# A change to a kernel

A Trainium2 kernel in Tile for eight cores. Each change is traced through the code before it is run; then its result is given, and at the end why.

## The reference

~~~python
import math
import jax
import jax.numpy as jnp
from jax import lax
import numpy as np
D_MODEL = 1024
BATCH = 1
SEQ = 256
DEPTH = 1
D_MIX = D_MODEL
CONV_WIDTH = D_MIX // 2
CONV_GROUPS = 8
CONV_K = 3
GLA_WIDTH = D_MIX - CONV_WIDTH
GLA_HEADS = 4
GLA_DV = GLA_WIDTH // GLA_HEADS
GLA_DK = GLA_DV // 2
GLA_RANK = 16
GLA_NORMALIZER = 16.0
GLA_CHUNK = 64
N_EXPERTS = 32
TOP_K = 4
D_FF = D_MODEL
SWIGLU_LIMIT = 7.0
SWIGLU_ALPHA = 1.702
MOE_BLOCK = 256
RMS_EPS = 1e-5
D_IN = 3 * CONV_WIDTH + 2 * GLA_HEADS * GLA_DK + 2 * GLA_WIDTH + GLA_RANK
kernel_name = "hybrid_conv_gla_moe_block"
def rmsnorm(x, g):
    xf = x.astype(jnp.float32)
    y = xf * lax.rsqrt(jnp.mean(xf * xf, axis=-1, keepdims=True) + RMS_EPS)
    return (y * g.astype(jnp.float32)).astype(x.dtype)
def gla_chunked(q, k, v, log_a):
    bsz, nh, s, dk = q.shape
    dv = v.shape[-1]
    n = s // GLA_CHUNK
    q = q.reshape(bsz, nh, n, GLA_CHUNK, dk)
    k = k.reshape(bsz, nh, n, GLA_CHUNK, dk)
    v = v.reshape(bsz, nh, n, GLA_CHUNK, dv)
    b = jnp.cumsum(log_a.reshape(bsz, nh, n, GLA_CHUNK, dk), axis=3)
    b_last = b[..., -1:, :]
    q_dec = q * jnp.exp(b)
    k_dec = k * jnp.exp(-b)
    mask = jnp.tril(jnp.ones((GLA_CHUNK, GLA_CHUNK), dtype=bool))
    scores = jnp.where(mask, jnp.einsum('bhncd,bhnjd->bhncj', q_dec, k_dec), 0.0)
    o_intra = jnp.einsum('bhncj,bhnjv->bhncv', scores, v)
    kv = jnp.einsum('bhncd,bhncv->bhndv', k * jnp.exp(b_last - b), v)
    decay = jnp.exp(b_last[..., 0, :])
    def step(state, inp):
        dec, kv_n = inp
        return dec[..., None] * state + kv_n, state
    init = jnp.zeros((bsz, nh, dk, dv), q.dtype)
    _, s_before = lax.scan(step, init, (jnp.moveaxis(decay, 2, 0), jnp.moveaxis(kv, 2, 0)))
    s_before = jnp.moveaxis(s_before, 0, 2)
    o_inter = jnp.einsum('bhncd,bhndv->bhncv', q_dec, s_before)
    return (o_intra + o_inter).reshape(bsz, nh, s, dv)
def hybrid_mixer(h, w_in, conv_w, w_gk_up, b_gk_up, gla_norm_g, w_out):
    bsz, s, _ = h.shape
    sizes = [CONV_WIDTH, CONV_WIDTH, CONV_WIDTH, GLA_HEADS * GLA_DK, GLA_HEADS * GLA_DK,
             GLA_WIDTH, GLA_WIDTH, GLA_RANK]
    splits = [int(v) for v in np.cumsum(sizes)[:-1]]
    proj = h @ w_in
    u_h, gate_b, gate_c, q, k, v, g_out, gk_low = jnp.split(proj, splits, axis=-1)
    u = gate_c * u_h
    u_pad = jnp.pad(u, ((0, 0), (CONV_K - 1, 0), (0, 0)))
    conv = conv_w[0] * u_pad[:, 0:s]
    for i in range(1, CONV_K):
        conv = conv + conv_w[i] * u_pad[:, i:i + s]
    y_conv = gate_b * conv
    gk = gk_low @ w_gk_up + b_gk_up
    log_a = jax.nn.log_sigmoid(gk.astype(jnp.float32)) / GLA_NORMALIZER
    def heads(t, d):
        return t.astype(jnp.float32).reshape(bsz, s, GLA_HEADS, d).transpose(0, 2, 1, 3)
    o = gla_chunked(heads(q, GLA_DK) * (GLA_DK ** -0.5), heads(k, GLA_DK),
                    heads(v, GLA_DV), heads(log_a, GLA_DK))
    o = rmsnorm(o, gla_norm_g)
    o = o.transpose(0, 2, 1, 3).reshape(bsz, s, GLA_WIDTH).astype(h.dtype)
    y_gla = o * jax.nn.silu(g_out)
    return jnp.concatenate([y_conv, y_gla], axis=-1) @ w_out
def moe(h, w_router, b_router, w_gate_up, b_gate_up, w_down, b_down):
    bsz, s, d = h.shape
    t = bsz * s
    xf = h.reshape(t, d)
    logits = (xf @ w_router + b_router).astype(jnp.float32)
    top_v, top_i = lax.top_k(logits, TOP_K)
    gates = jax.nn.softmax(top_v, axis=-1).astype(h.dtype)
    tk = t * TOP_K
    e_flat = top_i.reshape(tk).astype(jnp.int32)
    tok_flat = jnp.repeat(jnp.arange(t, dtype=jnp.int32), TOP_K)
    gate_flat = gates.reshape(tk)
    counts = jnp.zeros((N_EXPERTS,), jnp.int32).at[e_flat].add(1)
    padded = ((counts + MOE_BLOCK - 1) // MOE_BLOCK) * MOE_BLOCK
    pad_end = jnp.cumsum(padded)
    pad_start = pad_end - padded
    grp_start = jnp.cumsum(counts) - counts
    order = jnp.argsort(e_flat, stable=True)
    e_sorted = e_flat[order]
    dest = pad_start[e_sorted] + (jnp.arange(tk, dtype=jnp.int32) - grp_start[e_sorted])
    n_rows = (-(-tk // MOE_BLOCK)) * MOE_BLOCK + N_EXPERTS * MOE_BLOCK
    n_blocks = n_rows // MOE_BLOCK
    row_tok = jnp.full((n_rows,), t, jnp.int32).at[dest].set(tok_flat[order])
    row_gate = jnp.zeros((n_rows,), h.dtype).at[dest].set(gate_flat[order])
    block_expert = jnp.minimum(
        jnp.searchsorted(pad_end, jnp.arange(n_blocks, dtype=jnp.int32) * MOE_BLOCK, side='right'),
        N_EXPERTS - 1).astype(jnp.int32)
    x_pad = jnp.concatenate([xf, jnp.zeros((1, d), xf.dtype)], axis=0)
    x_blocks = x_pad[row_tok].reshape(n_blocks, MOE_BLOCK, d)
    def expert_block(args):
        xb, eid = args
        gu = xb @ w_gate_up[eid] + b_gate_up[eid]
        gate = jnp.minimum(gu[:, :D_FF], SWIGLU_LIMIT)
        up = jnp.clip(gu[:, D_FF:], -SWIGLU_LIMIT, SWIGLU_LIMIT)
        glu = gate * jax.nn.sigmoid(gate * SWIGLU_ALPHA)
        return ((up + 1.0) * glu) @ w_down[eid] + b_down[eid]
    out = lax.map(expert_block, (x_blocks, block_expert)).reshape(n_rows, d)
    y = jnp.zeros((t + 1, d), h.dtype).at[row_tok].add(out * row_gate[:, None])[:t]
    return y.reshape(bsz, s, d)
def setup_float32(seed: int = 0) -> dict:
    key = jax.random.key(0)
    ks = jax.random.split(key, 17)
    f32 = jnp.float32
    def nrm(k, shape, scale):
        return jax.random.normal(k, shape, f32) * scale
    return {
        "x": nrm(ks[0], (BATCH, SEQ, D_MODEL), 1.0),
        "norm_mix_g": 1.0 + nrm(ks[1], (DEPTH, D_MODEL), 0.02),
        "w_in": nrm(ks[2], (DEPTH, D_MODEL, D_IN), D_MODEL ** -0.5),
        "conv_w": nrm(ks[3], (DEPTH, CONV_K, CONV_WIDTH), CONV_K ** -0.5),
        "w_gk_up": nrm(ks[4], (DEPTH, GLA_RANK, GLA_HEADS * GLA_DK), GLA_RANK ** -0.5),
        "b_gk_up": nrm(ks[5], (DEPTH, GLA_HEADS * GLA_DK), 0.1),
        "gla_norm_g": 1.0 + nrm(ks[6], (DEPTH, GLA_DV), 0.02),
        "w_out": nrm(ks[7], (DEPTH, D_MIX, D_MODEL), D_MIX ** -0.5),
        "norm_ffn_g": 1.0 + nrm(ks[8], (DEPTH, D_MODEL), 0.02),
        "w_router": nrm(ks[9], (DEPTH, D_MODEL, N_EXPERTS), D_MODEL ** -0.5),
        "b_router": nrm(ks[10], (DEPTH, N_EXPERTS), 0.01),
        "w_gate_up": nrm(ks[11], (DEPTH, N_EXPERTS, D_MODEL, 2 * D_FF), D_MODEL ** -0.5),
        "b_gate_up": nrm(ks[12], (DEPTH, N_EXPERTS, 2 * D_FF), 0.02),
        "w_down": nrm(ks[13], (DEPTH, N_EXPERTS, D_FF, D_MODEL), D_FF ** -0.5),
        "b_down": nrm(ks[14], (DEPTH, N_EXPERTS, D_MODEL), 0.02),
        "norm_final_g": 1.0 + nrm(ks[15], (D_MODEL,), 0.02),
    }
def reference_float32(x, norm_mix_g, w_in, conv_w, w_gk_up, b_gk_up, gla_norm_g, w_out,
              norm_ffn_g, w_router, b_router, w_gate_up, b_gate_up, w_down, b_down,
              norm_final_g):
    for l in range(DEPTH):
        h = rmsnorm(x, norm_mix_g[l])
        x = x + hybrid_mixer(h, w_in[l], conv_w[l], w_gk_up[l], b_gk_up[l],
                             gla_norm_g[l], w_out[l])
        h = rmsnorm(x, norm_ffn_g[l])
        x = x + moe(h, w_router[l], b_router[l], w_gate_up[l], b_gate_up[l],
                    w_down[l], b_down[l])
    return rmsnorm(x, norm_final_g)
_drawn_inputs = setup_float32
def setup_float32(seed=0):
    import zlib
    import numpy as np
    out = dict(_drawn_inputs(seed))
    spreads = {}
    factors = {'gla_norm_g': 3.248,
     'b_router': 2.917,
     'b_gate_up': 6.225,
     'b_down': 7.204,
     'norm_final_g': 2.868}
    for name, (base, spread) in spreads.items():
        noise = np.random.default_rng([zlib.crc32(name.encode()), seed]).standard_normal(out[name].shape)
        drawn = base * np.exp(spread * noise) if base else spread * noise
        out[name] = jnp.asarray(drawn.astype(out[name].dtype))
    for name, factor in factors.items():
        out[name] = (out[name] * factor).astype(out[name].dtype)
    return out
def setup_inputs():
    return {k: jnp.asarray(v).astype(jnp.bfloat16) for k, v in setup_float32(0).items()}
def reference(**inputs):
    out = reference_float32(**{k: v.astype(jnp.float32) for k, v in inputs.items()})
    return jax.tree.map(lambda v: v.astype(jnp.bfloat16), out)
~~~

## The kernel

This version passes the check below. Lines that stand in the diff are not repeated here, as marked.

~~~python
# ... lines 1 to 5 stand in the diff
ALU = mybir.AluOpType
ACT = mybir.ActivationFunctionType
AX = mybir.AxisListType
EPS = 1e-5
GROUPS = [list(range(8))]
C = 64
def input_shard_spec():
    r8 = ("core_a", "core_b", "hbm")
    return {
        "conv_w": (None, None, r8),
        "w_gk_up": (None, None, ("core_a", "core_b")),
        "b_gk_up": (None, ("core_a", "core_b")),
        "gla_norm_g": (None, "hbm"),
        "w_gate_up": (None, r8, None, None),
        "b_gate_up": (None, r8, None),
        "w_down": (None, r8, None, None),
        "b_down": (None, r8, None),
    }
def kernel(tc, ins, outs):
# ... lines 25 to 30 stand in the diff
    x_d = ins["x"][0]
    out_d = outs[0][0]
    def dep(a, b):
# ... lines 34 to 70 stand in the diff
        xown = T("xown", [32, 1024], BF)
# ... lines 72 to 88 stand in the diff
            d = nc.sync.dma_start(out=out, in_=in_)
            if len(stream) >= 3:
                dep(d, stream[-3])
# ... lines 92 to 122 stand in the diff
        mc16 = T("mc16", [128, 128])
        G.tensor_scalar(mc16[:], mc[:], 1.0 / 16, None, ALU.mult)
        ms16 = T("ms16", [128, 128])
        G.affine_select(out=ms16[:], in_=ones_f[:], pattern=[[-1, 128]], compare_op=ALU.is_gt, fill=0.0, base=0, channel_multiplier=1)
# ... lines 127 to 133 stand in the diff
        io_s = T("io_s", [128, C])
        G.iota(io_s[:], pattern=[[1, C]], base=0, channel_multiplier=0, allow_small_or_imprecise_dtypes=True)
        ek_f = T("ek_f", [128, 16])
        V.tensor_reduce(ek_f[:], ident_f[:].rearrange("k (r m) -> k m r", r=8), axis=AX.X, op=ALU.add)
        ej = T("ej", [128, 2, 32], BF)
# ... lines 139 to 178 stand in the diff
                PE.matmul(p[0:m, :], wi[:, dt, c0:c0 + m], hT[:, dt, :], start=dt == 0, stop=dt == 7)
            return p
# ... lines 181 to 187 stand in the diff
        for j in range(2):
            PE.matmul(gg_ps[:, j, :], gkl[0:17, j * 128:(j + 1) * 128], wup[:], start=True, stop=True)
        la_a = T("la_a", [128, 2, 64])
        S.activation(la_a[:], gg_ps[:], ACT.Abs)
        la_m = T("la_m", [128, 2, 64])
        V.tensor_scalar(la_m[:], gg_ps[:], 0.0, None, ALU.min)
        S.activation(la_a[:], la_a[:], ACT.Exp, scale=-1.0)
        S.activation(la_a[:], la_a[:], ACT.Ln, bias=1.0)
        la = T("la", [128, 2, 128])
# ... lines 197 to 252 stand in the diff
            intra.append(PE.matmul(o_ps[:, j * 128:(j + 1) * 128], vt[:, j, :], sT[:, j, :], start=j == 0, stop=False, skip_group_check=True))
# ... lines 254 to 288 stand in the diff
                p = ps([128, 512])
# ... lines 290 to 296 stand in the diff
                cc.wait_inc(sem, inc, acquire=[dst])
            def ag(dst, src, sem):
# ... lines 299 to 305 stand in the diff
                cs = slice(h * 512, (h + 1) * 512)
                PE.matmul(p[:], ident[0:32, 0:32], xown[:, cs], start=True, stop=False)
                for j in range(2):
                    PE.matmul(p[:], ej[:, j, :], rx[:, j, cs], start=False, stop=j == 1)
                S.activation(junk[0:32, cs], p[:], ACT.Square, accum_out=ss2[:, h:h + 1])
                V.tensor_copy(x1[:, cs], p[:])
            r2 = T("r2", [32, 1])
            V.tensor_tensor(r2[:], ss2[:, 0:1], ss2[:, 1:2], ALU.add)
            V.tensor_scalar(r2[:], r2[:], 1.0 / 1024, EPS, ALU.mult, ALU.add)
            G.tensor_tensor(r2[:], r2[:], mhalf[:], ALU.pow)
            hx = T("hx", [32, 1056], BF)
            wrg = T("wrg", [128, 8, 32])
            for dt in range(8):
                G.tensor_scalar(wrg[:, dt, :], wr_b[:, dt, :], vecT[:, 8 + dt:9 + dt], None, ALU.mult)
            x1t_ps = ps([128, 8, 32])
            for dt in range(8):
                PE.transpose(x1t_ps[:, dt, :], x1[:, dt * 128:(dt + 1) * 128], ident_f[0:32, 0:32])
            x1t = T("x1t", [128, 8, 32])
            S.copy(x1t[:], x1t_ps[:])
            V.scalar_tensor_tensor(hx[:, 0:1024], x1[:], r2[:], gffb[:], ALU.mult, ALU.mult)
            lg_ps = ps([32, 32])
            for dt in range(8):
                PE.matmul(lg_ps[:], x1t[:, dt, :], wrg[:, dt, :], start=dt == 0, stop=dt == 7)
            lg = T("lg", [32, 32])
            V.scalar_tensor_tensor(lg[:], lg_ps[:], r2[:], brb[:], ALU.mult, ALU.add)
            mx, mi = T("mx", [32, 8]), T("mi", [32, 8], U32)
            V.max(mx[:], lg[:])
            V.max_index(mi[:], mx[:], lg[:])
            mif = T("mif", [32, 4])
            V.tensor_copy(mif[:], mi[:, 0:4])
            nm = T("nm", [32, 1])
            V.tensor_scalar(nm[:], mx[:, 0:1], -1.0, None, ALU.mult)
            ex, es = T("ex", [32, 4]), T("es", [32, 1])
            S.activation(ex[:], mx[:, 0:4], ACT.Exp, bias=nm[:], accum_out=es[:])
            V.reciprocal(es[:], es[:])
            V.tensor_scalar(ex[:], ex[:], es[:], None, ALU.mult)
            eq = T("eq", [32, 4, 32])
            V.tensor_tensor(eq[:], io_s[0:32, 0:32].unsqueeze(1).to_broadcast([32, 4, 32]), mif[:].unsqueeze(2).to_broadcast([32, 4, 32]), ALU.is_equal)
            V.tensor_tensor(eq[:], eq[:], ex[:].unsqueeze(2).to_broadcast([32, 4, 32]), ALU.mult)
            gsum = T("gsum", [32, 32])
            V.tensor_reduce(gsum[:], eq[:].rearrange("p k e -> p e k"), axis=AX.X, op=ALU.add)
            V.tensor_copy(hx[:, 1024:1056], gsum[:])
            ag(hall[:], hx[:], cc.sems[1])
            gf = T("gf", [128, 2, 4])
            V.tensor_copy(gf[:], hall[:, :, bass.ds(1024 + 4 * pid_v, 4)])
            mk = T("mk", [128, 2, 4], BF)
# ... lines 352 to 358 stand in the diff
            V.tensor_tensor(po[:], po[:], pos_ps[:], ALU.add)
            sel = T("sel", [128, 2, 4, C], BF)
            selg = T("selg", [128, 2, 4, C], BF)
            for j in range(2):
# ... lines 363 to 376 stand in the diff
                for j in range(2):
                    PE.transpose(p[:, st, j * 128:(j + 1) * 128], selg[:, j, 2 * st:2 * st + 2].rearrange("p e s -> p (e s)"), ident[:])
            V.tensor_copy(selT[:], p[:])
# ... lines 380 to 385 stand in the diff
                    PE.matmul(o, bgu[:, ft * 128:(ft + 1) * 128], ind[:, e, :], start=ft % 8 == 0, stop=False, skip_group_check=True)
# ... lines 387 to 393 stand in the diff
                V.tensor_scalar(um, up[:], 7.0, -7.0, ALU.min, ALU.max)
                V.scalar_tensor_tensor(um, um, 1.0, gm, ALU.add, ALU.mult)
# ... lines 396 to 402 stand in the diff
                do = wk.tile([128, 2, 256], BF, name="do")
                for st in range(2):
                    p = ps([128, 256])
                    for h in range(2):
                        e = 2 * st + h
# ... lines 408 to 414 stand in the diff
                    p = ps([128, 256])
                    for st in range(2):
                        PE.matmul(p[:], selT[:, st, j * 128:(j + 1) * 128], do[:, st, :], start=st == 0, stop=st == 1)
# ... lines 418 to 432 stand in the diff
~~~

## The check

Each version is built for the chip and then run in the instruction-level simulator with its race detector on. The run must end, and the outputs must be finite and agree with the reference within bounds. A version can fail by a data race, a semaphore race, a deadlock, NaN or inf, wrong values, a read of memory that it has not written, or a refusal by the build. The simulator fills memory that was never written with NaN and refuses most reads of bytes that still belong to an earlier tile. Tile gives a tile its slot at its first write; tiles of one tag take their slots in the order in which the code first writes them, while other ready work may be reordered; a deadlock over slots is found when the kernel is built.

## Change 1, to the kernel above

~~~diff
--- before.py
+++ after.py
@@ -1,5 +1,6 @@
 from concourse import mybir
 import concourse.bass as bass
+FH = mybir.dt.float16
 BF = mybir.dt.bfloat16
 F32 = mybir.dt.float32
 U32 = mybir.dt.uint32
@@ -25,6 +26,7 @@
     nc = tc.nc
     V, S, PE, G = nc.vector, nc.scalar, nc.tensor, nc.gpsimd
     pid = nc.sync.partition_id()
+    pid_a = nc.scalar.partition_id()
     pid_v = nc.vector.partition_id()
     head = pid // 2
     other = pid + 1 - 2 * (pid % 2)
@@ -34,37 +36,51 @@
         tc.add_manual_dep(a.ins, b.ins.name, mybir.DependencyInfo(mybir.DependencyClass.Sync, mybir.DependencyReason.DATA), reason="pace")
     def order(a, b):
         tc.add_manual_dep(a.ins, b.ins.name, mybir.DependencyInfo(mybir.DependencyClass.NoSync, mybir.DependencyReason.DATA), reason="order")
-    with tc.sbuf_pool(name="sb", bufs=1) as sb, tc.sbuf_pool(name="wgu", bufs=7) as wgup, \
+    with tc.sbuf_pool(name="sb", bufs=1) as sb, tc.sbuf_pool(name="wgu", bufs=28) as wgup, \
          tc.sbuf_pool(name="wk", bufs=2) as wk, tc.psum_pool(name="ps", bufs=8) as psp:
         def T(name, shape, dt=F32, tag=None):
             return sb.tile(shape, dt, name=name, tag=tag or name)
         def ps(shape, dt=F32):
             return psp.tile(shape, dt, name="ps", tag="ps")
+        S.preload_act_table_set("natural_log_exp_and_others")
+        ones_b = T("ones_b", [128, 512], BF)
+        V.memset(ones_b[:], 1.0)
+        ones_f = T("ones_f", [128, 128])
+        G.memset(ones_f[:], 1.0)
+        ident_f = T("ident_f", [128, 128])
+        G.affine_select(out=ident_f[:], in_=ones_f[:], pattern=[[-1, 128]], compare_op=ALU.is_equal, fill=0.0, base=0, channel_multiplier=1)
+        identh = T("identh", [128, 128], FH)
+        V.tensor_copy(identh[:], ident_f[:])
+        ident = T("ident", [128, 128], BF)
+        V.tensor_copy(ident[:], ident_f[:])
+        epst = T("epst", [128, 1])
+        V.memset(epst[:], EPS)
         x_sb = T("x_sb", [128, 2, 1024], BF, "s0")
-        for j in range(2):
-            nc.sync.dma_start(out=x_sb[:, j, :], in_=x_d[j * 128:(j + 1) * 128, :])
-        vec = T("vec", [32, 128], BF)
-        V.memset(vec[:], 0.0)
-        S.dma_start(out=vec[0:8, :], in_=ins["norm_mix_g"][0].rearrange("(a p) -> a p", p=128))
-        S.dma_start(out=vec[8:16, :], in_=ins["norm_ffn_g"][0].rearrange("(a p) -> a p", p=128))
-        S.dma_start(out=vec[16:19, 0:64], in_=ins["conv_w"][0])
-        S.dma_start(out=vec[19:20, 64:128], in_=ins["gla_norm_g"][:, :])
-        wup_b = T("wup_b", [17, 64], BF)
-        S.dma_start(out=wup_b[0:16, :], in_=ins["w_gk_up"][0])
-        S.dma_start(out=wup_b[16:17, :], in_=ins["b_gk_up"][:, :])
+        vecA = T("vecA", [8, 128], BF)
+        nc.sync.dma_start(out=x_sb[:, 0, :], in_=x_d[0:128, :])
+        S.dma_start(out=x_sb[:, 1, :], in_=x_d[128:256, :])
+        S.dma_start(out=vecA[:], in_=ins["norm_mix_g"][0].rearrange("(a p) -> a p", p=128))
         wi = T("wi", [128, 8, 528], BF, "s2")
         wv = ins["w_in"][0].rearrange("(a p) c -> p a c", p=128)
-        def ldw(dst, n, off):
-            return nc.sync.dma_start(out=wi[:, :, dst:dst + n], in_=wv[:, :, bass.ds(off, n)])
-        nc.sync.dma_start(out=wi[:, :, 512:528], in_=wv[:, :, 3072:3088])
-        ldw(192, 64, 1792 + 64 * head)
-        ldw(64, 64, 1536 + 64 * head)
-        ldw(256, 64, 2048 + 64 * other)
-        ldw(320, 64, 2048 + 64 * pid)
-        ldw(448, 64, 2560 + 64 * pid)
-        ldw(0, 64, 64 * pid)
-        ldw(384, 64, 1024 + 64 * pid)
-        ldw(128, 64, 512 + 64 * pid)
+        def ldw(eng, dst, n, off):
+            return eng.dma_start(out=wi[:, :, dst:dst + n], in_=wv[:, :, off if isinstance(off, slice) else bass.ds(off, n)])
+        ldw(S, 512, 16, slice(3072, 3088))
+        ldw(nc.sync, 192, 64, 1792 + 64 * head)
+        ldw(nc.sync, 256, 64, 2048 + 64 * other)
+        ldw(nc.sync, 320, 64, 2048 + 64 * pid)
+        ldw(S, 64, 64, 1536 + 64 * (pid_a // 2))
+        ldw(S, 0, 64, 64 * pid_a)
+        ldw(nc.sync, 128, 64, 512 + 64 * pid)
+        ldw(nc.sync, 384, 64, 1024 + 64 * pid)
+        ldw(nc.sync, 448, 64, 2560 + 64 * pid)
+        wup_b = T("wup_b", [17, 64], BF)
+        G.dma_start(out=wup_b[0:16, :], in_=ins["w_gk_up"][0])
+        G.dma_start(out=wup_b[16:17, :], in_=ins["b_gk_up"][:, :])
+        vecB = T("vecB", [32, 128], BF)
+        G.memset(vecB[:], 0.0)
+        G.dma_start(out=vecB[8:16, :], in_=ins["norm_ffn_g"][0].rearrange("(a p) -> a p", p=128))
+        G.dma_start(out=vecB[16:19, 0:64], in_=ins["conv_w"][0])
+        G.dma_start(out=vecB[19:20, 64:128], in_=ins["gla_norm_g"][:, :])
         wo = T("wo", [128, 1024], BF)
         nc.sync.dma_start(out=wo[0:64, :], in_=ins["w_out"][0][bass.ds(64 * pid, 64), :])
         nc.sync.dma_start(out=wo[64:128, :], in_=ins["w_out"][0][bass.ds(512 + 64 * pid, 64), :])
@@ -72,17 +88,17 @@
         nc.sync.dma_start(out=xown[0:16, :], in_=x_d[bass.ds(16 * pid, 16), :])
         nc.sync.dma_start(out=xown[16:32, :], in_=x_d[bass.ds(128 + 16 * pid, 16), :])
         wr_b = T("wr_b", [128, 8, 32], BF)
-        S.dma_start(out=wr_b[:], in_=ins["w_router"][0].rearrange("(a p) c -> p a c", p=128))
+        nc.sync.dma_start(out=wr_b[:], in_=ins["w_router"][0].rearrange("(a p) c -> p a c", p=128))
         brb = T("brb", [32, 32], BF)
-        S.dma_start(out=brb[:], in_=ins["b_router"][:, :].to_broadcast([32, 32]))
         gffb = T("gffb", [32, 1024], BF, "s4")
-        S.dma_start(out=gffb[:], in_=ins["norm_ffn_g"][:, :].to_broadcast([32, 1024]))
         bgu = T("bgu", [128, 2048], BF)
         G.memset(bgu[:], 0.0)
-        S.dma_start(out=bgu[0:4, :], in_=ins["b_gate_up"][0])
         bd = T("bd", [128, 1024], BF)
         G.memset(bd[:], 0.0)
-        S.dma_start(out=bd[0:4, :], in_=ins["b_down"][0])
+        G.dma_start(out=brb[:], in_=ins["b_router"][:, :].to_broadcast([32, 32]))
+        G.dma_start(out=gffb[:], in_=ins["norm_ffn_g"][:, :].to_broadcast([32, 1024]))
+        G.dma_start(out=bgu[0:4, :], in_=ins["b_gate_up"][0])
+        G.dma_start(out=bd[0:4, :], in_=ins["b_down"][0])
         wgu, wd = [], []
         stream = []
         def wload(out, in_):
@@ -92,31 +108,20 @@
             stream.append(d)
         for e in range(4):
             src = ins["w_gate_up"][0, e].rearrange("(a p) c -> p a c", p=128)
-            hv = []
-            for h in range(2):
-                t = wgup.tile([128, 4, 2048], BF, name="wt", tag="wt")
-                for dt in range(4):
-                    wload(t[:, dt, :], src[:, 4 * h + dt, :])
-                hv.append(t)
-            wgu.append(hv)
+            wgu.append([])
+            for dt in range(8):
+                t = wgup.tile([128, 2048], BF, name="wt", tag="wt")
+                wload(t[:], src[:, dt, :])
+                wgu[e].append(t)
         for c in range(4):
-            t = wgup.tile([128, 4, 8, 256], BF, name="wt", tag="wt")
+            wd.append([])
             for e in range(4):
                 src = ins["w_down"][0, e].rearrange("(a p) c -> p a c", p=128)
-                wload(t[:, e], src[:, :, c * 256:(c + 1) * 256])
-            wd.append(t)
-        ones_f = T("ones_f", [128, 128])
-        V.memset(ones_f[:], 1.0)
-        ones_b = T("ones_b", [128, 128], BF)
-        V.memset(ones_b[:], 1.0)
+                t = wgup.tile([128, 8, 256], BF, name="wt", tag="wt")
+                wload(t[:], src[:, :, c * 256:(c + 1) * 256])
+                wd[c].append(t)
         mhalf = T("mhalf", [32, 1])
         V.memset(mhalf[:], -0.5)
-        epst = T("epst", [128, 1])
-        V.memset(epst[:], EPS)
-        ident_f = T("ident_f", [128, 128])
-        G.affine_select(out=ident_f[:], in_=ones_f[:], pattern=[[-1, 128]], compare_op=ALU.is_equal, fill=0.0, base=0, channel_multiplier=1)
-        ident = T("ident", [128, 128], BF)
-        V.tensor_copy(ident[:], ident_f[:])
         mc = T("mc", [128, 128])
         G.affine_select(out=mc[:], in_=ones_f[:], pattern=[[1, 128]], compare_op=ALU.is_ge, fill=0.0, base=0, channel_multiplier=-1)
         G.memset(mc[0:64, 64:128], 0.0)
@@ -127,7 +132,7 @@
         G.memset(ms16[64:128, 0:64], 0.0)
         G.tensor_scalar(ms16[:], ms16[:], 1.0 / 16, None, ALU.mult)
         lp = T("lp", [128, 128], BF)
-        G.affine_select(out=lp[:], in_=ones_b[:], pattern=[[1, 128]], compare_op=ALU.is_gt, fill=0.0, base=0, channel_multiplier=-1)
+        G.affine_select(out=lp[:], in_=ones_b[:, 0:128], pattern=[[1, 128]], compare_op=ALU.is_gt, fill=0.0, base=0, channel_multiplier=-1)
         ind = T("ind", [128, 4, C], BF)
         G.memset(ind[:], 1.0)
         G.affine_select(out=ind[:], in_=ind[:], pattern=[[-1, 4], [0, C]], compare_op=ALU.is_equal, fill=0.0, base=0, channel_multiplier=1)
@@ -139,40 +144,50 @@
         G.memset(ej[:], 0.0)
         for j in range(2):
             V.tensor_copy(ej[:, j, 16 * j:16 * j + 16], ek_f[:])
+        def warm(n, after=None):
+            t = ps([128, 512])
+            for _ in range(n):
+                m = PE.matmul(t[:], ones_b[:, 0:128], ones_b[:], start=True, stop=True)
+                if after is not None:
+                    order(m, after)
+                after = m
+            return after
+        wm = warm(20)
         ss = T("ss", [128, 2])
         junk = T("junk", [128, 1024], BF)
         junk2 = T("junk2", [128, 1024], BF, "s3")
         S.activation(junk[:], x_sb[:, 0, :], ACT.Square, accum_out=ss[:, 0:1])
         V.scalar_tensor_tensor(junk2[:], x_sb[:, 1, :], 1.0, x_sb[:, 1, :], ALU.mult, ALU.mult, accum_out=ss[:, 1:2])
         rstd = T("rstd", [128, 2])
+        xn = T("xn", [128, 2, 1024], FH, "s1b")
         S.activation(rstd[:], ss[:], ACT.Ln, scale=1.0 / 1024, bias=epst[:])
         S.activation(rstd[:], rstd[:], ACT.Exp, scale=-0.5)
-        rb_ps = ps([128, 256])
-        diag = T("diag", [128, 2, 128])
-        for j in range(2):
-            V.tensor_scalar(diag[:, j, :], ident_f[:], rstd[:, j:j + 1], None, ALU.mult)
-            PE.matmul(rb_ps[:, j * 128:(j + 1) * 128], ones_f[:], diag[:, j, :], start=True, stop=True)
-        rb = T("rb", [128, 256])
-        S.copy(rb[:], rb_ps[:])
+        for j in range(2):
+            V.tensor_scalar(xn[:, j, :], x_sb[:, j, :], rstd[:, j:j + 1], None, ALU.mult)
+        va_ps = ps([128, 8], BF)
+        PE.transpose(va_ps[:], vecA[:], ident[0:8, 0:8])
+        gmix = T("gmix", [128, 8])
+        V.tensor_copy(gmix[:], va_ps[:])
+        hT = T("hT", [128, 8, 256], FH, "s1")
+        last = None
+        for q in range(4):
+            xt_ps = ps([128, 2, 256], FH)
+            for k in range(2):
+                dt = 2 * q + k
+                for j in range(2):
+                    last = PE.transpose(xt_ps[:, k, j * 128:(j + 1) * 128], xn[:, j, dt * 128:(dt + 1) * 128], identh[:])
+                if k == 0:
+                    V.tensor_scalar(hT[:, dt, :], xt_ps[:, k, :], gmix[:, dt:dt + 1], None, ALU.mult)
+                else:
+                    S.activation(hT[:, dt, :], xt_ps[:, k, :], ACT.Copy, scale=gmix[:, dt:dt + 1])
         vec_ps = ps([128, 32], BF)
-        PE.transpose(vec_ps[:], vec[:], ident[0:32, 0:32])
+        PE.transpose(vec_ps[:], vecB[:], ident[0:32, 0:32])
         vecT = T("vecT", [128, 32])
         V.tensor_copy(vecT[:], vec_ps[:])
         mxw = T("mxw", [128, 12, 256], F32, "mx")
         mxn = iter(range(12))
         def M():
             return mxw[:, next(mxn), :]
-        hT = T("hT", [128, 8, 256], BF, "s1")
-        for half in range(2):
-            xt_ps = ps([128, 4, 256], BF)
-            for q in range(4):
-                dt = half * 4 + q
-                for j in range(2):
-                    PE.transpose(xt_ps[:, q, j * 128:(j + 1) * 128], x_sb[:, j, dt * 128:(dt + 1) * 128], ident[:])
-                if half == 0:
-                    V.tensor_scalar(hT[:, dt, :], xt_ps[:, q, :], vecT[:, dt:dt + 1], None, ALU.mult)
-                else:
-                    S.activation(hT[:, dt, :], xt_ps[:, q, :], ACT.Copy, scale=vecT[:, dt:dt + 1])
         def proj(c0, m):
             p = ps([128, 256])
             for dt in range(8):
@@ -181,7 +196,7 @@
         gk_ps = proj(512, 16)
         gkl = T("gkl", [32, 256])
         V.memset(gkl[:], 1.0)
-        V.tensor_tensor(gkl[0:16, :], gk_ps[0:16, :], rb[0:16, :], ALU.mult)
+        V.tensor_copy(gkl[0:16, :], gk_ps[0:16, :])
         wup = T("wup", [17, 64])
         V.tensor_copy(wup[:], wup_b[:])
         gg_ps = ps([128, 2, 64])
@@ -197,56 +212,52 @@
         G.memset(la[:], 0.0)
         V.tensor_tensor(la[:, :, 64:128], la_m[:], la_a[:], ALU.subtract)
         kt = T("kt", [128, 2, 64])
-        vt = T("vt", [128, 2, 128], BF)
+        vt = T("vt", [128, 2, 128])
         for j in range(2):
             p = ps([128, 192])
             for dt in range(8):
                 PE.matmul(p[:], hT[:, dt, j * 128:(j + 1) * 128], wi[:, dt, 192:384], start=dt == 0, stop=dt == 7)
-            S.activation(kt[:, j, :], p[:, 0:64], ACT.Copy, scale=rstd[:, j:j + 1])
-            S.activation(vt[:, j, :], p[:, 64:192], ACT.Copy, scale=rstd[:, j:j + 1])
-        e1, e2, e3 = M(), M(), M()
-        for c0, e in ((0, e1), (128, e2), (384, e3)):
-            p = proj(c0, 128)
-            V.tensor_tensor(e, p[:], rb[:], ALU.mult)
+            S.copy(kt[:, j, :], p[:, 0:64])
+            V.tensor_copy(vt[:, j, :], p[:, 64:192])
         bT_ps = ps([128, 256])
         br_ps = ps([128, 2, 64])
         for j in range(2):
             PE.matmul(bT_ps[:, j * 128:(j + 1) * 128], la[:, j, :], mc16[:], start=True, stop=True)
             PE.matmul(br_ps[:, j, :], ms16[:], la[:, j, 64:128], start=True, stop=True)
         eb, enb, er = M(), M(), T("er", [128, 2, 64])
+        S.activation(er[:], br_ps[:], ACT.Exp)
         S.activation(eb, bT_ps[:], ACT.Exp)
         S.activation(enb, bT_ps[:], ACT.Exp, scale=-1.0)
-        S.activation(er[:], br_ps[:], ACT.Exp)
-        qd, kd = T("qd", [128, 256], BF), T("kd", [128, 256], BF)
-        G.memset(qd[:], 0.0)
-        G.memset(kd[:], 0.0)
-        V.scalar_tensor_tensor(qd[64:128, :], e1[64:128, :], 0.125, eb[64:128, :], ALU.mult, ALU.mult)
-        V.tensor_tensor(kd[64:128, :], e2[64:128, :], enb[64:128, :], ALU.mult)
-        kx = T("kx", [128, 2, 2, 128], BF)
+        kx = T("kx", [128, 2, 2, 128], F32, "hx")
         G.memset(kx[:], 0.0)
         for c in range(2):
             r = slice(64 * c, 64 * c + 64)
-            V.tensor_tensor(kx[r, :, c, 64:128], kt[r], er[r], ALU.mult)
-        sT = T("sT", [128, 2, 128], BF)
+            G.tensor_tensor(kx[r, :, c, 64:128], kt[r], er[r], ALU.mult)
+        p1 = proj(0, 128)
+        p2 = proj(128, 128)
+        hi, lo = slice(64, 128), slice(0, 64)
+        qd, kd = T("qd", [128, 256], F32, "selg"), T("kd", [128, 256], F32, "sel")
+        G.memset(qd[:], 0.0)
+        G.memset(kd[:], 0.0)
+        V.scalar_tensor_tensor(qd[hi, :], p1[hi, :], 0.125, eb[hi, :], ALU.mult, ALU.mult)
+        V.tensor_tensor(kd[hi, :], p2[hi, :], enb[hi, :], ALU.mult)
+        kv_ps = [ps([128, 128]) for _ in range(3)]
+        for n in range(3):
+            PE.matmul(kv_ps[n][:], kx[:, n // 2, n % 2, :], vt[:, n // 2, :], start=True, stop=True)
+        sT = T("sT", [128, 2, 128], F32, "selT")
         for j in range(2):
             p = ps([128, 128])
             cs = slice(j * 128, (j + 1) * 128)
             PE.matmul(p[:], kd[:, cs], qd[:, cs], start=True, stop=True)
             V.tensor_tensor(sT[:, j, :], p[:], mc[:], ALU.mult)
-        st_f = None
-        st_b = []
+        st = []
         for n in range(3):
-            p = ps([128, 128])
-            PE.matmul(p[:], kx[:, n // 2, n % 2, :], vt[:, n // 2, :], start=True, stop=True)
             f = T(f"st_f{n}", [128, 128])
             if n == 0:
-                V.tensor_copy(f[:], p[:])
+                S.copy(f[:], kv_ps[n][:])
             else:
-                V.scalar_tensor_tensor(f[:], st_f[:], eb[:, 64 * n + 63:64 * n + 64], p[:], ALU.mult, ALU.add)
-            b = T(f"st_b{n}", [128, 128], BF)
-            G.tensor_copy(b[:], f[:])
-            st_f = f
-            st_b.append(b)
+                V.scalar_tensor_tensor(f[:], st[-1][:], eb[:, 64 * n + 63:64 * n + 64], kv_ps[n][:], ALU.mult, ALU.add)
+            st.append(f)
         o_ps = ps([128, 256])
         intra = []
         for j in range(2):
@@ -254,35 +265,36 @@
         order(intra[1], intra[0])
         for n in range(1, 4):
             cs = slice(64 * n, 64 * n + 64)
-            order(PE.matmul(o_ps[:, cs], st_b[n - 1][:], qd[:, cs], start=False, stop=True, skip_group_check=True), intra[n // 2])
+            order(PE.matmul(o_ps[:, cs], st[n - 1][:], qd[:, cs], start=False, stop=True, skip_group_check=True), intra[n // 2])
         o2 = T("o2", [128, 256], BF)
         S.activation(o2[:], o_ps[:], ACT.Square)
         so_ps = ps([128, 256])
-        PE.matmul(so_ps[:], ones_b[:], o2[:], start=True, stop=True)
+        PE.matmul(so_ps[:], ones_b[:, 0:128], o2[:], start=True, stop=True)
         ro = M()
-        S.activation(ro, so_ps[:], ACT.Ln, scale=1.0 / 128, bias=epst[:])
-        S.activation(ro, ro, ACT.Exp, scale=-0.5)
-        hi = slice(64, 128)
+        S.activation(ro[hi], so_ps[hi, :], ACT.Ln, scale=1.0 / 128, bias=epst[hi])
+        S.activation(ro[hi], ro[hi], ACT.Exp, scale=-0.5)
+        p3 = proj(384, 128)
         gs, gd = M(), M()
-        S.activation(gd[hi], e3[hi], ACT.Exp, scale=-1.0)
-        V.tensor_scalar(gd[hi], gd[hi], 1.0, None, ALU.add)
-        V.reciprocal(gd[hi], gd[hi])
-        V.scalar_tensor_tensor(gs[hi], e3[hi], vecT[hi, 19:20], gd[hi], ALU.mult, ALU.mult)
-        yT = T("yT", [128, 256], BF)
-        V.tensor_tensor(gs[hi], gs[hi], ro[hi], ALU.mult)
-        V.tensor_tensor(yT[hi], o_ps[hi], gs[hi], ALU.mult)
-        lo = slice(0, 64)
-        uc, cv = T("uc", [64, 258]), M()[0:64, :]
+        V.tensor_scalar(gd[hi], p3[hi, :], -1.0, 80.0, ALU.mult, ALU.min)
+        S.activation(gd[hi], gd[hi], ACT.Exp)
+        S.activation(gd[hi], gd[hi], ACT.Ln, bias=1.0)
+        S.activation(gd[hi], gd[hi], ACT.Exp, scale=-1.0)
+        V.scalar_tensor_tensor(gs[hi], p3[hi, :], vecT[hi, 19:20], gd[hi], ALU.mult, ALU.mult)
+        yT = T("yT", [128, 256], FH)
+        V.tensor_tensor(gs[hi], gs[hi], o_ps[hi, :], ALU.mult)
+        V.tensor_tensor(yT[hi], gs[hi], ro[hi], ALU.mult)
+        uc, cv, ug = T("uc", [64, 258]), M()[0:64, :], M()[0:64, :]
         G.memset(uc[:, 0:2], 0.0)
-        G.tensor_tensor(uc[:, 2:258], e1[lo], e3[lo], ALU.mult)
+        S.copy(ug, p1[lo, :])
+        V.tensor_tensor(uc[:, 2:258], ug, p3[lo, :], ALU.mult)
         G.tensor_scalar(cv, uc[:, 0:256], vecT[lo, 16:17], None, ALU.mult)
         V.scalar_tensor_tensor(cv, uc[:, 1:257], vecT[lo, 17:18], cv, ALU.mult, ALU.add)
         V.scalar_tensor_tensor(cv, uc[:, 2:258], vecT[lo, 18:19], cv, ALU.mult, ALU.add)
-        V.tensor_tensor(yT[lo], cv, e2[lo], ALU.mult)
-        px = T("px", [128, 2, 1024], BF, "s0")
-        rx = T("rx", [128, 2, 1024], BF)
+        V.tensor_tensor(yT[lo], cv, p2[lo, :], ALU.mult)
+        px = T("px", [128, 2, 1024], FH, "s0")
+        rx = T("rx", [128, 2, 1024], FH)
         hall = T("hall", [128, 2, 1056], BF)
-        oall = T("oall", [128, 2, 1024], BF)
+        oall = T("oall", [128, 2, 1026], BF)
         ry = [T(f"ry{c}", [128, 2, 256], BF) for c in range(4)]
         for j in range(2):
             for h in range(2):
@@ -290,7 +302,7 @@
                 cs = slice(h * 512, (h + 1) * 512)
                 PE.matmul(p[:], yT[:, j * 128:(j + 1) * 128], wo[:, cs], start=True, stop=True)
                 (V.tensor_copy if h else S.copy)(px[:, j, cs], p[:])
-        cc_cm = tc.collective(replica_groups=GROUPS, shared_outs=[rx[:], hall[:], oall[:]] + [r[:] for r in ry], sems=7)
+        cc_cm = tc.collective(replica_groups=GROUPS, shared_outs=[rx[:], hall[:], oall[:]] + [r[:] for r in ry], sems=10)
         with cc_cm as cc:
             def a2a(dst, src, sem):
                 inc = cc.remote_dma_broadcast_einops(dst, src, remote_sem=sem, rearrange="R (S p) j f -> S (R p) j f")
@@ -299,7 +311,7 @@
                 inc = cc.remote_dma_broadcast_einops(dst, src, remote_sem=sem, repeat="R (j p) f -> S (R p) j f", sizes={"j": 2})
                 cc.wait_inc(sem, inc, acquire=[dst])
             a2a(rx[:], px[:], cc.sems[0])
-            x1 = T("x1", [32, 1024])
+            x1 = T("x1", [32, 1024], F32, "s1b")
             ss2 = T("ss2", [32, 2])
             for h in range(2):
                 p = ps([32, 512])
@@ -352,7 +364,7 @@
             V.tensor_scalar(mk[:], gf[:], 0.0, None, ALU.is_gt)
             pos_ps = ps([128, 2, 4])
             PE.matmul(pos_ps[:, 0, :], lp[:], mk[:, 0, :], start=True, stop=True)
-            PE.matmul(pos_ps[:, 1, :], ones_b[:], mk[:, 0, :], start=True, stop=False)
+            PE.matmul(pos_ps[:, 1, :], ones_b[:, 0:128], mk[:, 0, :], start=True, stop=False)
             PE.matmul(pos_ps[:, 1, :], lp[:], mk[:, 1, :], start=False, stop=True)
             po = T("po", [128, 2, 4])
             V.tensor_scalar(po[:], mk[:], -1000.0, 1000.0, ALU.mult, ALU.add)
@@ -363,14 +375,7 @@
                 V.tensor_tensor(sel[:, j], po[:, j].unsqueeze(2).to_broadcast([128, 4, C]), io_s[:].unsqueeze(1).to_broadcast([128, 4, C]), ALU.is_equal)
             for j in range(2):
                 G.tensor_tensor(selg[:, j], sel[:, j], gf[:, j].unsqueeze(2).to_broadcast([128, 4, C]), ALU.mult)
-            xg = T("xg", [128, 8, 256], BF, "s0")
-            for q in range(4):
-                p = ps([128, 2, 256])
-                for k in range(2):
-                    dt = 2 * q + k
-                    for j in range(2):
-                        PE.matmul(p[:, k, :], hall[:, j, dt * 128:(dt + 1) * 128], sel[:, j].rearrange("p e s -> p (e s)"), start=j == 0, stop=j == 1)
-                (V.tensor_copy if q % 2 else S.copy)(xg[:, 2 * q:2 * q + 2, :], p[:])
+            xg = T("xg", [128, 4, 8, C], BF, "s0")
             selT = T("selT", [128, 2, 256], BF)
             p = ps([128, 2, 256], BF)
             for st in range(2):
@@ -380,6 +385,11 @@
             mow = T("mow", [128, 2, 3, 8, C], F32, "mx")
             acts = T("acts", [128, 4, 8, C], BF, "s2")
             for e in range(4):
+                p = ps([128, 8, C])
+                for dt in range(8):
+                    for j in range(2):
+                        PE.matmul(p[:, dt, :], hall[:, j, dt * 128:(dt + 1) * 128], sel[:, j, e, :], start=j == 0, stop=j == 1)
+                (V.tensor_copy if e % 2 else S.copy)(xg[:, e], p[:])
                 gp, up = ps([128, 8, C]), ps([128, 8, C])
                 for ft in range(16):
                     o = (gp if ft < 8 else up)[:, ft % 8, :]
@@ -387,7 +397,7 @@
                 for dt in range(8):
                     for ft in range(16):
                         o = (gp if ft < 8 else up)[:, ft % 8, :]
-                        PE.matmul(o, wgu[e][dt // 4][:, dt % 4, ft * 128:(ft + 1) * 128], xg[:, dt, e * C:(e + 1) * C], start=False, stop=dt == 7, skip_group_check=True)
+                        PE.matmul(o, wgu[e][dt][:, ft * 128:(ft + 1) * 128], xg[:, e, dt, :], start=False, stop=dt == 7, skip_group_check=True)
                 gm, sg, um = (mow[:, e % 2, i] for i in range(3))
                 V.tensor_scalar(gm, gp[:], 7.0, None, ALU.min)
                 S.activation(sg, gm, ACT.Sigmoid, scale=1.702)
@@ -396,7 +406,8 @@
                 V.tensor_tensor(acts[:, e], um, sg, ALU.mult)
             gfin = T("gfin", [32, 1024], BF, "s4")
             G.dma_start(out=gfin[:], in_=ins["norm_final_g"][:].unsqueeze(0).to_broadcast([32, 1024]))
-            x2 = T("x2", [32, 1024], F32, "s1")
+            r3 = T("r3", [32, 1])
+            res = T("res", [128, 2, 1024], BF, "s1")
             ss3 = T("ss3", [32, 4])
             for c in range(4):
                 cs = slice(c * 256, (c + 1) * 256)
@@ -408,7 +419,7 @@
                         o = p[64 * h:64 * h + 64, :]
                         PE.matmul(o, ind[:, e, :], bd[:, cs], start=True, stop=False, skip_group_check=True)
                         for ft in range(8):
-                            PE.matmul(o, acts[:, e, ft, :], wd[c][:, e, ft, :], start=False, stop=ft == 7, skip_group_check=True)
+                            PE.matmul(o, acts[:, e, ft, :], wd[c][e][:, ft, :], start=False, stop=ft == 7, skip_group_check=True)
                     (V.tensor_copy if st else S.copy)(do[:, st, :], p[:])
                 py = wk.tile([128, 2, 256], BF, name="py")
                 for j in range(2):
@@ -418,15 +429,21 @@
                     (V.tensor_copy if j else S.copy)(py[:, j, :], p[:])
                 a2a(ry[c][:], py[:], cc.sems[2 + c])
                 p = ps([32, 256])
+                PE.matmul(p[:], ident_f[0:32, 0:32], x1[:, cs], start=True, stop=False)
                 for j in range(2):
-                    PE.matmul(p[:], ej[:, j, :], ry[c][:, j, :], start=j == 0, stop=j == 1)
-                V.tensor_tensor(x2[:, cs], p[:], x1[:, cs], ALU.add)
-                S.activation(junk[0:32, cs], x2[:, cs], ACT.Square, accum_out=ss3[:, c:c + 1])
-            r3 = T("r3", [32, 1])
-            V.tensor_reduce(r3[:], ss3[:], axis=AX.X, op=ALU.add)
-            V.tensor_scalar(r3[:], r3[:], 1.0 / 1024, EPS, ALU.mult, ALU.add)
-            G.tensor_tensor(r3[:], r3[:], mhalf[:], ALU.pow)
-            of = T("of", [32, 1024], BF, "s3")
-            V.scalar_tensor_tensor(of[:], x2[:], r3[:], gfin[:], ALU.mult, ALU.mult)
-            ag(oall[:], of[:], cc.sems[6])
-        nc.sync.dma_start(out=out_d.rearrange("(j q) d -> q j d", q=128), in_=oall[:])
+                    PE.matmul(p[:], ej[:, j, :], ry[c][:, j, :], start=False, stop=j == 1)
+                S.activation(junk[0:32, cs], p[:], ACT.Square, accum_out=ss3[:, c:c + 1])
+                of = wk.tile([32, 258], BF, name="of")
+                V.tensor_tensor(of[:, 0:256], p[:], gfin[:, cs], ALU.mult)
+                w = 256
+                if c == 2:
+                    V.tensor_reduce(r3[:], ss3[:, 0:3], axis=AX.X, op=ALU.add)
+                    V.tensor_scalar(r3[:], r3[:], 1.0 / 1024, EPS, ALU.mult, ALU.add)
+                if c == 3:
+                    V.scalar_tensor_tensor(r3[:], ss3[:, 3:4], 1.0 / 1024, r3[:], ALU.mult, ALU.add)
+                    G.tensor_tensor(of[:, 256:258].bitcast(F32), r3[:], mhalf[:], ALU.pow)
+                    w = 258
+                ag(oall[:, :, c * 256:c * 256 + w], of[:, 0:w], cc.sems[6 + c])
+        for j in range(2):
+            V.tensor_scalar(res[:, j, :], oall[:, j, 0:1024], oall[:, j, 1024:1026].bitcast(F32), None, ALU.mult)
+            nc.sync.dma_start(out=out_d[j * 128:(j + 1) * 128, :], in_=res[:, j, :])
~~~

### Trace

1. Hunks in order.
   - `FH` is fp16; `pid_a` is a ScalarE partition id.
   - `wgu` goes from 7 to 28 bufs. Constants move up; `identh`, `vecA` and `vecB` appear.
   - `ldw` is spread over sync and ScalarE; small loads move to GpSimd.
   - Weight tiles become `[128, 2048]` and `[128, 8, 256]`.
   - `warm(20)`; `xn` is normalised before the transposes, so `rb` and `diag` go.
   - The GLA section becomes fp32 under shared tags `hx`, `sel`, `selg`, `selT`; `p1`, `p2`, `p3` stay in PSUM; the gate is made from Exp/Ln.
   - `yT`, `px`, `rx` are fp16; `oall` is 1026 wide; 10 semaphores.
   - `xg` is built per expert; the final gather is split in four with `r3` carried in the last two columns.

2. Weight slots. The old pool was 7 × 4·2048·2 B = 114688 B; the new one is 28 × 4096 B = 114688 B. There are 32 gate/up tiles and 16 down tiles. Tile 29 waits for `wgu[0][0]`, and tile 48 for the 20th release, `wgu[2][3]`. Expert 0 reads only tiles 1 to 8 and expert 2 tiles 17 to 24, so every release depends on tiles loaded no later than itself. `wload` paces each load on `stream[-3]`, an earlier one. The sync loads that the mixer needs, and `wr_b`, stand before the stream. No cycle.

3. Space. Growth: `ones_b` +768, `identh` +256, `vecA` +256, `vt` +512, and `of` two slots of about 544 each. Shrinkage: `diag` and `rb` 2048, `kx` 1024, `qd`/`kd` 1024, `sT` 512, the three `st_b` 768. `xn` takes 4096 B, but `x1` shares its tag `s1b`. The net falls.

4. Shared tags. `kx` is 2048 B beside `hx` at 2112; `qd`, `kd` and `sT` are 1024 each beside `selg`, `sel` and `selT` at 1024. Each GLA tile's last reader (the `kv_ps` and `o_ps` matmuls) precedes `px`, on which the later tenants depend through `rx`. `res` follows `hT`, last read by `proj(384, 128)`. `x1` follows `xn`, last read by the transposes. Each second tenant is first written downstream of the first one's death.

5. Does folding `rstd` into `xn` lose or double a scale? `hT` is now x·rstd·g. `kt`, `vt`, `gkl`, `qd` and `kd` drop the factor once each. Columns: 0 to 63 u, 64 to 127 q, 128 to 191 gate_b, 192 to 255 k, 384 to 447 gate_c, 448 to 511 g_out. Thus `p1[lo]*p3[lo]` is u·gate_c, `p2[lo]` is gate_b, and `p1[hi]`, `p2[hi]` are q and k. The algebra matches the reference.

6. Unwritten bytes? `vecB` is memset over 32 rows, then rows 8 to 19 are loaded; `vecT` columns 8 to 15 and 16 to 19 are the ones read, while columns 0 to 7 are replaced by `gmix`. `gkl` is memset to 1, so row 16 keeps the bias one. `ro`, `gd` and `gs` are written and read on `hi` only. M() hands out eb, enb, ro, gs, gd, cv, ug: 7 of 12. Columns 256 and 257 of `of` are sent only at c = 3, after the pow writes them.

7. PSUM slots in the mixer. `p2` lives until `yT[lo]`, which needs `p3`. Could `p3` be starved? When it asks, the unavoidable holders are `p2`, `o_ps` and `so_ps`, plus `p1` until `S.copy(ug, ...)`. The three `kv_ps` are freed by the state updates and the two score banks by the `sT` products, none of which needs `p3`. Strict rotation would hand `p3` the slot of `p2`, eight tiles earlier, and hang; but the allocator takes from a free pool, so another bank serves. Four holders out of 8.

8. Operand rules. The Trainium skill's PSUM page allows VectorE at most one tensor input from PSUM and GpSimd none. `gs` takes `p3` with `gd`; then `gs` with `o_ps`; `uc` takes `ug` (the copy of `p1`) with `p3`; `yT[lo]` takes `cv` with `p2`. The `kx` products on GpSimd read `kt` and `er`, both SBUF. Paired SBUF inputs start in the same quadrant. fp32 matmuls pair fp32 with fp32 (`kx`/`vt`, `kd`/`qd`, `vt`/`sT`, `st`/`qd`, `ident_f`/`x1`). fp16 meets bf16 in `hT`×`wi`, `yT`×`wo` and `ej`×`rx`; the Trainium skill does not say whether two 16-bit formats may mix, so that stays a residual risk. fp16 transposes write fp16 in aligned even runs, as the PSUM page wants.

9. Numerical range. The gate takes min(-x, 80); exp(80) is about 5.5e34, and exp(-80) is tiny but finite. Values in `yT` and `px` are of order one to tens, far below fp16's 65504.

10. The new `xg` bank. `p` is 8·64·4 = 2048 B, exactly one bank. For dt = 0: j = 0 starts, j = 1 adds; dt = 1's start then clears the bits of the bank, not the data, so finished columns survive. Trouble would come if dt = 1, j = 0 ran before dt = 0, j = 1, which is conceivable since `sel[:, 1]` is made after `sel[:, 0]`. Two TensorE instructions on one bank of a tile are kept in queue order, and the Trainium skill's PSUM page says matmuls complete in program order; the code's own `order(intra[1], intra[0])` leaves a little doubt about whether tracing order is always kept. `warm` overwrites one unread bank with an explicit chain.

11. `oall` pieces. Columns are 0, 256, 512 each of width 256, then 768 with width 258, ending at 1026. Semaphores: 0, 1, 2 to 5, 6 to 9, each used once, 10 declared. No wait can be met by another piece's increment. Each `ag` acquires its own slice before `res` reads. The fp32 field of plane j = 1 sits at 2052 + 2048 = 4100 B, and in `of` at 512 B, both multiples of 4.

12. `of` has two slots; c = 2 reuses the slot sent at c = 0, and its write follows the tracked read by the send. The internals of `cc.remote_dma_broadcast_einops` are not printed here.

13. Is `r3` right? c = 2 gives (s0+s1+s2)/1024 + EPS; c = 3 adds s3/1024 and raises to -0.5. Row (j p) of core R lands at partition 16R+p, plane j, with its own `r3`, and `res` multiplies that plane by it. The residual enters through `ident_f` × `x1` with start=True, `ry` then accumulates, and the square reads the total. Engines sharing that bank are serialised.

14. Queue order across cores. Each core issues a2a c, then ag c, in the same order, and ag c needs peers' a2a c and ag c, nothing later. No circular wait.

15. No printed line yields a fault. The riskiest new access is the packed `r3` column, closed by the c = 3 width of 258 and the slice acquire. Remaining doubt lies in the mixed fp16/bf16 matmuls, the preload call and the per-dt groups in one bank. The version is expected to pass.

Verdict before the run: it passes the check (chance of passing: 73 in 100).

### Result

The version produced NaN or inf.

~~~text
concourse.bass_interp.WorkerFailure: Worker process crashed during simulation: 4 (exit code 1)
Worker 4 raised bass_rust.NonfiniteError: of_1547 has 1 nan elements, 0.012112403100775194%
~~~

## Trying a fix

On worker 4, `of_1547` holds 1 NaN element, 0.0121 percent, which is 1 in 8256 = 32 × 258: the whole `of` tile at c = 3, read as bf16. `G.tensor_tensor(of[:, 256:258].bitcast(F32), ...)` writes a finite fp32 value, but `ag` sends `of[:, 0:w]` as bf16. Column 256 or 257 is then the low half of that value, arbitrary mantissa bits; a half with all exponent bits set and a nonzero fraction is a bf16 NaN. About 254 of 65536 patterns are such, and eight cores send 256 values. A repair can send only finite bf16 elements while keeping precision. A rounded part and a bf16 remainder do this without changing the collective's views; the receiver adds them in fp32. No other printed transfer packs fp32 into bf16.

~~~diff
--- before.py
+++ after.py
@@ -408,4 +408,5 @@
             G.dma_start(out=gfin[:], in_=ins["norm_final_g"][:].unsqueeze(0).to_broadcast([32, 1024]))
             r3 = T("r3", [32, 1])
+            rs = T("rs", [128, 2])
             res = T("res", [128, 2, 1024], BF, "s1")
             ss3 = T("ss3", [32, 4])
@@ -442,8 +443,11 @@
                 if c == 3:
                     V.scalar_tensor_tensor(r3[:], ss3[:, 3:4], 1.0 / 1024, r3[:], ALU.mult, ALU.add)
-                    G.tensor_tensor(of[:, 256:258].bitcast(F32), r3[:], mhalf[:], ALU.pow)
+                    G.tensor_tensor(r3[:], r3[:], mhalf[:], ALU.pow)
+                    V.tensor_copy(of[:, 256:257], r3[:])
+                    V.tensor_tensor(of[:, 257:258], r3[:], of[:, 256:257], ALU.subtract)
                     w = 258
                 ag(oall[:, :, c * 256:c * 256 + w], of[:, 0:w], cc.sems[6 + c])
         for j in range(2):
-            V.tensor_scalar(res[:, j, :], oall[:, j, 0:1024], oall[:, j, 1024:1026].bitcast(F32), None, ALU.mult)
+            V.tensor_tensor(rs[:, j:j + 1], oall[:, j, 1024:1025], oall[:, j, 1025:1026], ALU.add)
+            V.tensor_scalar(res[:, j, :], oall[:, j, 0:1024], rs[:, j:j + 1], None, ALU.mult)
             nc.sync.dma_start(out=out_d[j * 128:(j + 1) * 128, :], in_=res[:, j, :])
~~~

Both sent columns are now bf16 numbers made from a finite positive root, so neither can be NaN. Their sum keeps about 16 bits, more than the bf16 output needs. The width stays 258, no semaphore changes, and `rs` adds 8 bytes of data per partition. The sum reads `oall` after the same acquire. The remaining risk is a wrong value or a race at the end of the run, which the stop at the last gather hid; this weighs little. Chance of passing: 88 in 100.

The patched version passed the check.

The run bears out the NaN in the packed column: with a bf16 part and a bf16 remainder in its place the check passes. The patch cures it, since the tile now holds finite bf16 only and no check is touched. It does not show what a chip does; the patched version was not run on one. It gives up the full fp32 `r3`. The dtype of the send was another place to mend.

## Why change 1 failed

The deciding rule is that the simulator tests a read for NaN in the dtype of the operand that reads, not in the dtype that wrote. It is inferred from the message and from the run that passed once the columns held true bf16 values.

Before the change `r3` stayed on its core: `of` was scaled by it first, and every column that `ag` sent was written as bf16.

A same-dtype DMA copies bytes, and in the failing version `res` reads the field back through `.bitcast(F32)`. On a chip the value would arrive intact; only the checker objects.

The trace in hindsight. Step 11 went wrong by stopping short. It checked the offsets of the packed field (512 B in `of`, 4100 B for plane 1) and the semaphores, but not the dtype under which `of[:, 0:w]` is sent. Step 15 then called "the packed `r3` column" the riskiest new access and closed it by "the c = 3 width of 258 and the slice acquire", assuming that bytes written are bytes safe to read. Its opening, "No printed line yields a fault", was therefore false. Step 9 tested ranges of values only, not the bits of a half fp32.

The print showed it: the tile is `wk.tile([32, 258], BF, name="of")`, the write is bitcast to F32, and the send is not. The check lists "NaN or inf" among the failures, apart from its demand that the outputs be finite.

Step 4 has a slip that changes nothing: the last reader of `kd` is the score matmul `PE.matmul(p[:], kd[:, cs], qd[:, cs], ...)`, not a `kv_ps` or `o_ps` matmul. It still comes before `px`.

These figures hold on a recount: 114688 B for the weight slots, tile 48 against `wgu[2][3]`, seven M() calls, 2048 B for the `xg` bank. The fp16/bf16 mix that step 8 left open also stands in the patched version, so there it is accepted by the build and the simulator.

To carry over. Where a change packs an fp32 value into columns of a bf16 tile, check the dtype of every access to those columns, transfers included: the low half read as bf16 can be a NaN pattern that this simulator rejects.
